# A change to a kernel

A Trainium2 kernel in raw Bass. Each change is traced through the code before it is run; then its result is given, and at the end why.

## The inputs

From the reference program:

~~~python
D_MODEL = 2048
BATCH = 1
SEQ = 256
DEPTH = 2
N_MIXERS = 2
N_MLA_LAYERS = (DEPTH + 1) // 2
N_SB_LAYERS = DEPTH // 2
MLA_HEADS = 16
Q_LORA_RANK = 512
KV_LORA_RANK = 512
QK_NOPE_DIM = 128
QK_ROPE_DIM = 64
V_HEAD_DIM = 128
ROPE_THETA = 10000.0
SB_HEADS = 16
SB_HEAD_DIM = 128
D_FF = ((8 * D_MODEL + 3 * 256 - 1) // (3 * 256)) * 256
Q_BLOCK = 128
RMS_EPS = 1e-6
kernel_name = "hybrid_mla_stickbreaking_trunk"
_drawn_inputs = setup_inputs
def setup_inputs(seed: int = 0) -> dict:
    key = jax.random.key(seed)
    ks = jax.random.split(key, 16)
    def dense(k, shape):
        return jax.random.normal(k, shape, jnp.float32) * (shape[-2] ** -0.5)
    def gain(k, shape):
        return 1.0 + 0.02 * jax.random.normal(k, shape, jnp.float32)
    x = jax.random.normal(ks[0], (BATCH, SEQ, D_MODEL), jnp.float32)
    positions = jnp.broadcast_to(jnp.arange(SEQ, dtype=jnp.int32), (BATCH, SEQ))
    return {
        "x": x,
        "positions": positions,
        "attn_norm": gain(ks[1], (DEPTH, D_MODEL)),
        "mla_w_in": dense(ks[2], (N_MLA_LAYERS, D_MODEL, Q_LORA_RANK + KV_LORA_RANK + QK_ROPE_DIM)),
        "mla_q_norm": gain(ks[3], (N_MLA_LAYERS, Q_LORA_RANK)),
        "mla_kv_norm": gain(ks[4], (N_MLA_LAYERS, KV_LORA_RANK)),
        "mla_w_uq": dense(ks[5], (N_MLA_LAYERS, Q_LORA_RANK, MLA_HEADS * (QK_NOPE_DIM + QK_ROPE_DIM))),
        "mla_w_ukv": dense(ks[6], (N_MLA_LAYERS, KV_LORA_RANK, MLA_HEADS * (QK_NOPE_DIM + V_HEAD_DIM))),
        "mla_w_o": dense(ks[7], (N_MLA_LAYERS, MLA_HEADS * V_HEAD_DIM, D_MODEL)),
        "sb_w_in": dense(ks[8], (N_SB_LAYERS, D_MODEL, 3 * SB_HEADS * SB_HEAD_DIM)),
        "sb_w_o": dense(ks[9], (N_SB_LAYERS, SB_HEADS * SB_HEAD_DIM, D_MODEL)),
        "ffn_norm": gain(ks[10], (DEPTH, D_MODEL)),
        "ffn_w_gate_up": dense(ks[11], (DEPTH, D_MODEL, 2 * D_FF)),
        "ffn_w_down": dense(ks[12], (DEPTH, D_FF, D_MODEL)),
        "final_norm": gain(ks[13], (D_MODEL,)),
    }
def setup_inputs(seed=0):
    import zlib
    import numpy as np
    out = dict(_drawn_inputs(seed))
    spreads = {}
    factors = {'attn_norm': 3.774,
     'mla_q_norm': 8.0,
     'mla_kv_norm': 8.0,
     'ffn_norm': 2.836,
     'final_norm': 2.764}
    for name, (base, spread) in spreads.items():
        noise = np.random.default_rng([zlib.crc32(name.encode()), seed]).standard_normal(out[name].shape)
        drawn = base * np.exp(spread * noise) if base else spread * noise
        out[name] = __import__('jax').numpy.asarray(drawn.astype(out[name].dtype))
    for name, factor in factors.items():
        out[name] = (out[name] * factor).astype(out[name].dtype)
    return out
~~~

## The kernel

This version passes the check below. Parts that the changes do not touch are left out, as marked.

~~~python
from contextlib import ExitStack
import numpy as np
import concourse.bass as bass
from concourse import mybir
F32 = mybir.dt.float32
F32R = mybir.dt.float32r
BF16 = mybir.dt.bfloat16
I32 = mybir.dt.int32
ACT = mybir.ActivationFunctionType
ALU = mybir.AluOpType
AX_X = mybir.AxisListType.X
P = 128
M = 2
D = 2048
KD = D // P
LORA = 512
KL = LORA // P
NOPE, ROPE, VD = 128, 64, 128
HEADS, GH = 16, 4
GROUPS = HEADS // GH
FF = 5632
KF = FF // P
CW = 512
PAIRS = FF // CW
HW = 1024
RAW, CUT = 8, 4
# ... lines 27 to 33 left out
class Body:
    def __init__(self, name, n, iters=1, slot0=0):
        self.name, self.n, self.iters, self.slot0 = name, n, iters, slot0
    def raw(self, j):
        return (self.slot0 + j) % RAW
    def cut(self, j):
        return (self.slot0 + j) % CUT
class Stream:
    def __init__(self, bodies):
        self.bodies = bodies
# ... lines 44 to 72 left out
    def number(self, b, it, j):
        return it * b.n + (b.base + j)
    def landed(self, b, it, j):
        return it * (16 * b.per[b.raw(j)]) + 16 * (b.fills[b.raw(j)] + j // RAW + 1)
def trunk(nc, x, positions, attn_norm, mla_w_in, mla_q_norm, mla_kv_norm, mla_w_uq, mla_w_ukv,
          mla_w_o, sb_w_in, sb_w_o, ffn_norm, ffn_w_gate_up, ffn_w_down, final_norm, inv_freq, out):
    bodies = {
# ... lines 80 to 86 stand in the diff
        "down1a": Body("down1a", 44), "down1b": Body("down1b", 44),
    }
    st = Stream(list(bodies.values()))
    def rows(w, k, n, c0, cols):
        return w[k * P:(k + n) * P, bass.ds(c0, cols)].rearrange("(t p) c -> p t c", p=P)
# ... lines 92 to 99 stand in the diff
                return rows(w_uq, 0, KL, (it + g) * HQ + 256 * j, 256)
# ... lines 101 to 118 stand in the diff
        "down1a": src_down(ffn_w_down[1], 0), "down1b": src_down(ffn_w_down[1], 2),
    }
    with ExitStack() as ctx:
# ... lines 122 to 130 left out
        def sem(name):
            return ctx.enter_context(nc.semaphore(name))
        h = sb("h", [P, M, D], F32)
        xt_hi = sb("xt_hi", [P, KD, M * P], F32R)
        xt_lo = sb("xt_lo", [P, KD, M * P], F32R)
        gfin = at("gfin", [P, D], F32, top[0] - size([P, KD, M * P], F32R))
        w_raw = sb("w_raw", [P, RAW, HW], F32)
        w_hi = sb("w_hi", [P, CUT, HW], F32R)
        w_lo = sb("w_lo", [P, CUT, HW], F32R)
        area = (top[0] + 63) // 64 * 64
        hid_hi = sb("hid_hi", [P, KF, M * P], F32R)
        hid_lo = sb("hid_lo", [P, KF, M * P], F32R)
# ... lines 143 to 148 left out
        ot_hi = part("ot_hi", [P, HEADS, M * P], F32R)
        ot_lo = part("ot_lo", [P, HEADS, M * P], F32R)
        qkt = part("qkt", [P, GH, 2, M * P], F32)
        pb = part("pb", [P, 2, 3 * P], F32)
        pt = part("pt", [P, 2, 3 * P], F32)
        mixer_top = area_top[0]
        ct_hi = part("ct_hi", [P, 2 * KL, M * P], F32R)
# ... lines 156 to 169 left out
        hm = sb("hm", [P, M, CW], F32)
        junk = [t_[:, :, :].rearrange("p m c -> p (m c)").bitcast(BF16) for t_ in (sg, hm)]
        ident = sb("ident", [P, P], F32)
# ... lines 173 to 177 left out
        NG = 4 * KD + 2 * KL
        gain_rows = sb("gain_rows", [NG, P], F32)
        gain = sb("gain", [P, NG], F32)
        pos_i = sb("pos_i", [P, M], I32)
        pos_f = sb("pos_f", [P, M], F32)
        inv_f = sb("inv_f", [P, ROPE // 2], F32)
        ang = sb("ang", [P, M, ROPE // 2], F32)
        turns = sb("turns", [P, M, ROPE // 2], F32)
        red_s = sb("red_s", [P, M, ROPE // 2], F32)
        red_c = sb("red_c", [P, M, ROPE // 2], F32)
        rope_c = sb("rope_c", [P, M, ROPE], F32)
        rope_s = sb("rope_s", [P, M, ROPE], F32)
        r_t1 = sb("r_t1", [P, M, GH, ROPE], F32)
        r_t2 = sb("r_t2", [P, M, GH, ROPE], F32)
        kr = sb("kr", [P, M, ROPE], F32)
        kr_pad = sb("kr_pad", [P, 2, M, P], F32)
# ... lines 194 to 200 left out
        rstd = sb("rstd", [P, M], F32)
        rstd_q = sb("rstd_q", [P, M], F32)
# ... lines 203 to 210 left out
        acc = [[bank(f"acc{a}{m}", [P, CW]) for m in range(M)] for a in range(2)]
        tp = [bank(f"tp{b}", [P, CW]) for b in range(2)]
        sc = bank("sc", [P, CW])
        pv = bank("pv", [P, CW])
        zb = [sc, tp[1]]
        landed = [sem(f"w_landed{s}") for s in range(RAW)]
# ... lines 217 to 223 stand in the diff
        pool_step = sem("pool_step")
        gain_full = sem("gain_full")
        gain_done = sem("gain_done")
        acc_free = [[sem(f"acc{a}{m}_free") for m in range(M)] for a in range(2)]
        tp_full = [sem(f"tp{b}_full") for b in range(2)]
        tp_free = [sem(f"tp{b}_free") for b in range(2)]
# ... lines 230 to 236 left out
        rope_ready = sem("rope_ready")
        angles_done = sem("angles_done")
        sin_done = sem("sin_done")
        pos_landed = sem("pos_landed")
        kr_step = sem("kr_step")
        kr_done = sem("kr_done")
# ... lines 243 to 257 left out
        pv_free = sem("pv_free")
# ... lines 259 to 265 left out
        a_done = sem("a_masked")
# ... lines 267 to 278 stand in the diff
                    if j in b.raw_gap:
                        sp.wait_ge(lo_done, st.number(b, it, j) - b.raw_gap[j])
# ... lines 281 to 286 stand in the diff
                else:
# ... lines 288 to 297 left out
        def _(pool):
# ... lines 299 to 311 left out
            pool.affine_select(out=strict[:, :], in_=strict[:, :], compare_op=ALU.is_gt, fill=0.0,
# ... lines 313 to 319 stand in the diff
        ACC0["gu0"], ACC1["gu0"] = ACC0["wo0"] + 2, ACC1["wo0"] + 2
# ... lines 321 to 323 left out
        ACC0["gu1"], ACC1["gu1"] = ACC0["wo1"] + 2, ACC1["wo1"] + 2
# ... lines 325 to 331 stand in the diff
        TP0["sb"], TP1["sb"] = TP0["pair0"] + PAIRS, TP1["pair0"] + PAIRS
# ... lines 333 to 340 left out
        N_ATTN0, N_Q, N_KV, N_FFN0, N_ATTN1, N_FFN1, N_FINAL = range(7)
        @block.tensor
        def _(pe):
# ... lines 344 to 359 left out
            def turn(b, before, tiles):
                if not (isinstance(before, int) and before == 0):
                    pe.wait_ge(tp_free[b], before)
                for n, tile in enumerate(tiles):
                    mm = pe.transpose(tp[b][:, n * P:(n + 1) * P], tile, ident[:, :])
                mm.then_inc(tp_full[b], 1)
            def tiles_of(src, k):
                return [src[:, m, kk * P:(kk + 1) * P] for kk in (k, k + 1) for m in range(M)]
# ... lines 368 to 374 stand in the diff
            def turned_h(phase, u):
                pe.wait_ge(tp_free[u % 2], (TP0, TP1)[u % 2][phase] + u // 2 + 1)
# ... lines 377 to 412 left out
            def mla_attention(g, j):
# ... lines 414 to 417 left out
                if j == 0:
# ... lines 419 to 430 stand in the diff
                    q_k(3)
# ... lines 432 to 446 left out
            def mla_group(b, it, g, before):
                a0, a1 = g * 2 + ACC0["mla"], g * 2 + ACC1["mla"]
                for j in range(3):
                    products(b, it, j, j // 2, ct_hi, ct_lo, 0, KL, 256, c0=256 * (j % 2), first=True,
                             last=True, free=(a0, None, a1)[j])
                    before(j)
# ... lines 453 to 471 stand in the diff
                        turn_h(nxt, j - 12)
# ... lines 473 to 481 left out
            def turn_pair(layer, c, u):
                if u == 0:
                    for m in range(M):
                        pe.wait_ge(acc_free[1][m], c + (ACC1[f"gu{layer}"] + 1))
                turn(u, c + (TP0, TP1)[u][f"pair{layer}"], tiles_of(hm, 2 * u))
            def ffn(layer):
# ... lines 488 to 490 left out
                for j in range(8, 16):
                    products(first, 0, j, 1, xt_hi, xt_lo, 2 * (j % 8), 2, CW, first=j == 8, last=j == 15,
# ... lines 493 to 510 stand in the diff
                if j == 0:
                    for m in range(M):
                        pe.wait_ge(acc_free[0][m], g * 2 + ACC0["sb"] + 2)
# ... lines 514 to 541 left out
                              skip_group_check=True).then_inc(logw_full, 1)
# ... lines 543 to 576 stand in the diff
            with pe.Fori(0, GROUPS - 1) as it:
                mla_group(bodies["mla"], it, it + 1, lambda j: mla_attention(it, j))
# ... lines 579 to 592 stand in the diff
            project_out(bodies["wo1b"], "wo1", None, HEADS, "gu1")
            ffn(1)
        @block.scalar
        def _(act):
            def cut(target):
                if target is None:
                    return
                b, it, j = target
                act.wait_ge(landed[b.raw(j)], st.landed(b, it, j))
                if j in b.cut_gap:
                    act.wait_ge(half_used, st.number(b, it, j) - b.cut_gap[j])
                act.activation(w_hi[:, b.cut(j), :], w_raw[:, b.raw(j), :], ACT.Copy).then_inc(hi_done, 1)
# ... lines 605 to 615 left out
            def chunk_full(b, it, j):
                act.wait_ge(half_used, st.number(b, it, j) + 1)
            def turned_hi(u, count, thi, dst, gains):
                act.wait_ge(tp_full[u], count)
                if gains is None:
                    act.activation(dst, tp[u][:, :].rearrange("p (t c) -> p t c", t=2), ACT.Copy)\
                       .then_inc(t_hi_done, 1)
                else:
                    act.activation(dst[:, 0, :], tp[u][:, 0:M * P], ACT.Copy, scale=gain[:, gains:gains + 1])
                    act.activation(dst[:, 1, :], tp[u][:, M * P:], ACT.Copy,
                                   scale=gain[:, gains + 1:gains + 2]).then_inc(t_hi_done, 1)
            def turned_h(phase, u, g0):
                turned_hi(u % 2, (TP0, TP1)[u % 2][phase] + u // 2 + 1, None,
                          xt_hi[:, 2 * u:2 * u + 2, :], g0 + 2 * u)
            def squares(src, scratch, halves=range(M)):
                for m in halves:
                    act.activation(scratch[m], src[:, m, :], ACT.Square, accum_out=ssq[:, m:m + 1])\
                       .then_inc(ssq_done, 1)
# ... lines 634 to 640 left out
            def phase_start(phase, norm, g0, j):
                if j + 2 < 8:
                    turned_h(phase, j + 2, g0)
# ... lines 644 to 651 stand in the diff
                                act.wait_ge(acc_free[1][m], ACC1[phase])
                    squares(h, junk, [j - 5])
# ... lines 654 to 680 stand in the diff
# ... lines 681 to 684 left out
                if j == 8:
                    act.wait_ge(acc_free[0][0], 1)
                    act.wait_ge(acc_free[0][1], 1)
# ... lines 688 to 709 stand in the diff
                    act.wait_ge(tp_full[(x_ + 1) % 2], (v1, v0)[x_ % 2] + (1, 2, 2, 3)[x_])
                    act.activation(qkt[:, x_, :, :], tp[(x_ + 1) % 2][:, :].rearrange("p (s c) -> p s c", s=2),
                                   ACT.Copy).then_inc(tp_free[(x_ + 1) % 2], 1)
# ... lines 713 to 740 left out
            def mla_take(b, it, j, g):
# ... lines 742 to 748 left out
                if j in (4, 6):
                    a = (j - 4) // 2
                    chunk_full(b, it, j)
                    act.activation(kvg[:, 0, 2 * a:2 * a + 2, :].rearrange("p h c -> p (h c)"),
                                   acc[a][0][:, :], ACT.Copy, scale=rstd_kv[:, 0:1])\
# ... lines 754 to 764 stand in the diff
                mla_take(b, it, j, 0)
            def side_mla(b, it, j):
                mla_attention(it, j, lambda: mla_take(b, it, 2, it + 1))
                if j != 2:
# ... lines 769 to 776 stand in the diff
# ... lines 777 to 784 left out
            def hidden_hi(layer, c, u):
                turned_hi(u, c + ((TP0, TP1)[u][f"pair{layer}"] + 1), None,
                          hid_hi[:, bass.ds(c * 4 + 2 * u, 2), :], None)
            def ffn(layer):
# ... lines 789 to 795 left out
                def side_gu(b, it, j):
                    if j in (1, 2):
                        hidden_hi(layer, it, j - 1)
                    if j == 7:
# ... lines 800 to 807 stand in the diff
                if j < 4:
                    act.wait_ge(tp_full[0], g * GH + (TP0["sba"] + j + 1))
# ... lines 810 to 824 left out
                if 0 <= x_ < GH:
# ... lines 826 to 833 stand in the diff
# ... lines 834 to 845 left out
# ... lines 846 to 855 stand in the diff
            run("wo1b", first_turns(1))
# ... lines 857 to 862 stand in the diff
                        for m in range(M):
                            act.wait_ge(acc_free[a][m], (ACC0, ACC1)[a]["down1"] + n // 2 + 1)
# ... lines 865 to 881 left out
        def _(dve):
# ... lines 883 to 887 left out
            def cut(target):
                if target is None:
                    return
                b, it, j = target
                dve.wait_ge(hi_done, st.number(b, it, j) + 1)
                dve.tensor_tensor(w_lo[:, b.cut(j), :], w_raw[:, b.raw(j), :], w_hi[:, b.cut(j), :].bitcast(F32),
                                  ALU.subtract).then_inc(lo_done, 1)
# ... lines 895 to 905 left out
            def chunk_full(b, it, j):
                dve.wait_ge(half_used, st.number(b, it, j) + 1)
# ... lines 908 to 919 left out
            def turned_h(phase, u, g0):
                turned_lo(u % 2, THI[phase] + u + 1, xt_lo[:, 2 * u:2 * u + 2, :], xt_hi[:, 2 * u:2 * u + 2, :],
                          g0 + 2 * u)
            def mean_square(norm, width):
                dve.wait_ge(ssq_done, M * (norm + 1))
                dve.tensor_scalar(ms[:, :], ssq[:, :], 1.0 / width, EPS, ALU.mult, ALU.add).then_inc(ms_done, 1)
            def refine(norm, out_):
                dve.wait_ge(y0_done, norm + 1)
                if norm:
                    dve.wait_ge(rstd_done, norm)
                chain(dve.tensor_tensor(nt[:, :], y0[:, :], y0[:, :], ALU.mult))
                chain(dve.tensor_tensor(nt[:, :], nt[:, :], ms[:, :], ALU.mult))
                chain(dve.tensor_scalar(nt[:, :], nt[:, :], -0.5, 1.5, ALU.mult, ALU.add))
                dve.tensor_tensor(out_[:, :], y0[:, :], nt[:, :], ALU.mult).then_inc(rstd_done, 1)
            def phase_start(phase, norm, g0, j):
# ... lines 935 to 938 left out
# ... lines 939 to 950 stand in the diff
# ... lines 951 to 981 left out
            def side_win(b, it, j):
                phase_start("win", N_ATTN0, G_ATTN[0], j)
                if j == 7:
                    chunk_full(b, it, j)
                    dve.wait_ge(rstd_done, N_ATTN0 + 1)
                    dve.tensor_scalar(sg[:, 1, :], acc[0][1][:, :], rstd[:, 1:2], None, ALU.mult)\
                       .then_inc(acc_free[0][1], 1)
                if j == 8:
# ... lines 990 to 1018 stand in the diff
                                  ALU.subtract).then_inc(pv_free, 1)
# ... lines 1020 to 1069 left out
            def mla_take(b, it, j, g):
                if j == 2:
                    chunk_full(b, it, j)
                    q_ = qg[:, 1, :, :].rearrange("p h c -> p (h c)")
                    dve.tensor_scalar(q_[:, 0:CW], acc[0][1][:, :], rstd_q[:, 1:2], None, ALU.mult)\
# ... lines 1075 to 1081 stand in the diff
                        qr = qg[:, m, :, NOPE:NOPE + ROPE]
                        turn_by_angles(qr, m, GH, q_step, g * 6 + 3 * m, [qrg[:, m, :, :]], q_rope)
                if j in (4, 6):
                    a = (j - 4) // 2
                    chunk_full(b, it, j)
                    dve.tensor_scalar(kvg[:, 1, 2 * a:2 * a + 2, :].rearrange("p h c -> p (h c)"),
                                      acc[a][1][:, :], rstd_kv[:, 1:2], None, ALU.mult)\
                       .then_inc(acc_free[a][1], 1)
            def side_mla0(b, it, j):
# ... lines 1091 to 1098 stand in the diff
                if j == 2:
                    dve.wait_ge(tp_full[0], it * 5 + (TP0["mla"] + 3))
# ... lines 1101 to 1104 left out
            def add_chunk(b, it, j, a, n):
                chunk_full(b, it, j)
                cols = bass.ds(n * CW, CW)
                for m in range(M):
                    dve.tensor_tensor(h[:, m, cols], acc[a][m][:, :], h[:, m, cols], ALU.add)\
# ... lines 1110 to 1124 stand in the diff
                for m in range(M):
                    dve.wait_ge(acc_free[0][m], c + (ACC0[f"gu{layer}"] + 1))
# ... lines 1127 to 1129 left out
            def hidden_lo(layer, c, u):
                k = bass.ds(c * 4 + 2 * u, 2)
                turned_lo(u, c * 2 + (THI[f"pair{layer}"] + u + 1), hid_lo[:, k, :], hid_hi[:, k, :], None)
            def ffn(layer):
# ... lines 1134 to 1140 left out
                def side_gu(b, it, j):
                    if j in (1, 2):
                        hidden_lo(layer, it, j - 1)
                    if j == 15:
# ... lines 1145 to 1152 stand in the diff
                def diagonal(t_):
# ... lines 1154 to 1168 left out
                if 0 <= x_ < GH:
                    dve.wait_ge(a_exp_done, head(x_) + 1)
                    w_ = diagonal(pt[:, x_ % 2, :])
# ... lines 1172 to 1179 stand in the diff
                       .then_inc(acc_free[c % 2][1], 1)
# ... lines 1181 to 1199 left out
                wo_adds(0)(b, it, j)
# ... lines 1201 to 1215 stand in the diff
                    dve.wait_ge(gfin_landed, 16)
                    dve.wait_ge(ssq_done, M * N_FINAL + M * (n + 1))
# ... lines 1218 to 1224 stand in the diff
            dve.tensor_scalar(ms[:, :], ssq[:, :], 1.0 / D, EPS, ALU.mult, ALU.add).then_inc(ms_done, 1)
# ... lines 1226 to 1248 left out
~~~

## The check

Each version is built for the chip and then run in the instruction-level simulator with its race detector on. The run must end, and the outputs must be finite and agree with the reference within bounds. A version can fail by a data race, a semaphore race, a deadlock, NaN or inf, wrong values, a read of memory that it has not written, or a refusal by the build. The simulator fills memory that was never written with NaN and refuses most reads of bytes that still belong to an earlier tile.

## Change 1, to the kernel above

~~~diff
--- before.py
+++ after.py
@@ -80,7 +80,8 @@
         "win": Body("win", 17, slot0=7),
         "mla0": Body("mla0", 7), "mla": Body("mla", 7, GROUPS - 1),
         "wo0a": Body("wo0a", 16), "wo0b": Body("wo0b", 16),
-        "gu0a": Body("gu0a", 16), "gu0": Body("gu0", 16, PAIRS - 1), "down0": Body("down0", 44, 2),
+        "gu0a": Body("gu0a", 16), "gu0": Body("gu0", 16, PAIRS - 1),
+        "down0a": Body("down0a", 44), "down0b": Body("down0b", 44),
         "sb0": Body("sb0", 24), "sb": Body("sb", 24, GROUPS - 1),
         "wo1a": Body("wo1a", 16), "wo1b": Body("wo1b", 16),
         "gu1a": Body("gu1a", 16), "gu1": Body("gu1", 16, PAIRS - 1),
@@ -92,8 +93,14 @@
     w_in, w_uq, w_ukv = mla_w_in[0], mla_w_uq[0], mla_w_ukv[0]
     HQ = GH * (NOPE + ROPE)
     HKV = GH * (NOPE + VD)
+    KR_HALF = 12
+    WIN = [(0, k) for k in range(8)] + [(1, k) for k in range(8)]
+    WIN.insert(KR_HALF, (2, 0))
+    WO = [(0, k) for k in range(7)] + [(1, 0), (0, 7)] + [(1, k) for k in range(1, 8)]
+    SB = [(0, k) for k in range(8)] + [(1, 0)] + [(2, k) for k in range(8)] + [(1, k) for k in range(1, 8)]
     def src_win(it, j):
-        return rows(w_in, 2 * (j % 8), 2, CW * (j // 8), CW) if j < 16 else rows(w_in, 0, KD, 2 * LORA, ROPE)
+        c, k = WIN[j]
+        return rows(w_in, 2 * k, 2, CW * c, CW) if c < 2 else rows(w_in, 0, KD, 2 * LORA, ROPE)
     def src_mla(g):
         def src(it, j):
             if j < 3:
@@ -101,18 +108,18 @@
             return rows(w_ukv, 2 * ((j - 3) % 2), 2, (it + g) * HKV + CW * ((j - 3) // 2), CW)
         return src
     def src_wo(w, n):
-        return lambda it, j: rows(w, 2 * (j % 8), 2, CW * (n + j // 8), CW)
+        return lambda it, j: rows(w, 2 * WO[j][1], 2, CW * (n + WO[j][0]), CW)
     def src_gu(w, c):
         return lambda it, j: rows(w, 2 * (j % 8), 2, (it + c) * CW + FF * (j // 8), CW)
     def src_down(w, c):
         return lambda it, j: rows(w, 2 * (j % 22), 2, (2 * it + c + j // 22) * CW, CW)
     def src_sb(g):
-        return lambda it, j: rows(sb_w_in[0], 2 * (j % 8), 2, (it + g) * CW + D * (j // 8), CW)
+        return lambda it, j: rows(sb_w_in[0], 2 * SB[j][1], 2, (it + g) * CW + D * SB[j][0], CW)
     source = {
         "win": src_win, "mla0": src_mla(0), "mla": src_mla(1),
         "wo0a": src_wo(mla_w_o[0], 0), "wo0b": src_wo(mla_w_o[0], 2),
         "gu0a": src_gu(ffn_w_gate_up[0], 0), "gu0": src_gu(ffn_w_gate_up[0], 1),
-        "down0": src_down(ffn_w_down[0], 0),
+        "down0a": src_down(ffn_w_down[0], 0), "down0b": src_down(ffn_w_down[0], 2),
         "sb0": src_sb(0), "sb": src_sb(1),
         "wo1a": src_wo(sb_w_o[0], 0), "wo1b": src_wo(sb_w_o[0], 2),
         "gu1a": src_gu(ffn_w_gate_up[1], 0), "gu1": src_gu(ffn_w_gate_up[1], 1),
@@ -217,7 +224,8 @@
         hi_done = sem("w_hi_done")
         lo_done = sem("w_lo_done")
         half_used = sem("w_half_used")
-        x_landed = [sem(f"x_landed{c}") for c in range(2)]
+        x_landed = [sem(f"x_landed{c}") for c in range(D // CW)]
+        attn_gains_landed = sem("attn_gains_landed")
         small_landed = sem("small_landed")
         gfin_landed = sem("gfin_landed")
         consts_done = sem("consts_done")
@@ -267,12 +275,15 @@
         out_stored = sem("out_stored")
         G_ATTN, G_FFN, G_Q, G_KV = (0, KD), (2 * KD, 3 * KD), 4 * KD, 4 * KD + KL
         block = ctx.enter_context(nc.Block())
+        kr_turned = pt[0:ROPE, 0, 0:M * P]
         x_v = x[0].rearrange("(m p) d -> p m d", p=P)
         out_v = out[0].rearrange("(m p) d -> p m d", p=P)
         @block.sync
         def _(sp):
-            for m in range(M):
-                sp.dma_start(h[:, m, 0:HW], x_v[:, m, 0:HW]).then_inc(x_landed[0], 16)
+            def load_x(c):
+                cols = slice(c * CW, (c + 1) * CW)
+                sp.dma_start(h[:, :, cols], x_v[:, :, cols]).then_inc(x_landed[c], 16)
+            load_x(0)
             def load(b, it):
                 for j in range(b.n):
                     s = b.raw(j)
@@ -281,6 +292,8 @@
                     src = source[b.name](it, j)
                     dst = w_raw[:, s, :].rearrange("p (t c) -> p t c", t=src.shape[1])
                     sp.dma_start(dst, src).then_inc(landed[s], 16)
+                    if b.name == "win" and j in (3, 4):
+                        load_x(j - 1)
             for b in st.bodies:
                 if b.iters == 1:
                     load(b, 0)
@@ -313,7 +326,17 @@
                                base=0, pattern=[[1, P]], channel_multiplier=-1).then_inc(consts_done, 1)
             pool.affine_select(out=neg_tri[:, :], in_=neg_tri[:, :], compare_op=ALU.is_ge, fill=0.0,
                                base=0, pattern=[[-1, P]], channel_multiplier=1).then_inc(consts_done, 1)
-        CONSTS, SMALL = 7, 4
+            pool.dma_start(gain_rows[G_Q:G_Q + KL, :], mla_q_norm.rearrange("l (k p) -> (l k) p", p=P))\
+                .then_inc(small_landed, 16)
+            pool.dma_start(gain_rows[G_KV:G_KV + KL, :], mla_kv_norm.rearrange("l (k p) -> (l k) p", p=P))\
+                .then_inc(small_landed, 16)
+            pool.dma_start(gain_rows[2 * KD:4 * KD, :], ffn_norm.rearrange("l (k p) -> (l k) p", p=P))\
+                .then_inc(small_landed, 16)
+            with nc.allow_non_contiguous_dma(reason="256 positions, once"):
+                pool.dma_start(pos_i[:, :], positions.rearrange("b (m p) -> p (b m)", p=P))\
+                    .then_inc(pos_landed, 16)
+            pool.dma_start(inv_f[:, :], inv_freq.partition_broadcast(P)).then_inc(pos_landed, 16)
+        CONSTS, SMALL = 7, 3
         ACC0 = {"win": 0, "mla": 2}
         ACC1 = {"win": 0, "mla": 1}
         ACC0["wo0"], ACC1["wo0"] = ACC0["mla"] + 2 * GROUPS, ACC1["mla"] + 2 * GROUPS
@@ -325,7 +348,7 @@
         ACC0["down1"], ACC1["down1"] = ACC0["gu1"] + PAIRS, ACC1["gu1"] + PAIRS
         ACC0["end"], ACC1["end"] = ACC0["down1"] + 2, ACC1["down1"] + 2
         UH = KD // 4
-        TP0 = {"win": 0, "lat": UH, "mla": UH + 3}
+        TP0 = {"win": 0, "lat": UH, "mla": UH + 4}
         TP1 = {"win": 0, "lat": UH, "mla": UH + 2}
         TP0["gu0"], TP1["gu0"] = TP0["mla"] + 5 * GROUPS, TP1["mla"] + 4 * GROUPS
         TP0["pair0"], TP1["pair0"] = TP0["gu0"] + UH, TP1["gu0"] + UH
@@ -368,7 +391,7 @@
             def turn_h(phase, u):
                 for m in range(M):
                     if phase == "win":
-                        pe.wait_ge(x_landed[u // 4], 16 * M)
+                        pe.wait_ge(x_landed[u // 2], 16)
                     else:
                         pe.wait_ge(acc_free[u // 2 % 2][m], (ACC0, ACC1)[u // 2 % 2][phase] - 1 + u // 4)
                 turn(u % 2, (TP0, TP1)[u % 2][phase] + u // 2, tiles_of(h, 2 * u))
@@ -419,12 +442,13 @@
                     pe.wait_ge(q_rope, g * 2 + 2)
                     for m in range(M):
                         pe.wait_ge(acc_free[0][m], g * 2 + ACC0["mla"] + 2)
-                        pe.wait_ge(acc_free[1][m], g * 2 + ACC1["mla"] + 2)
                     turn(0, v0, [qrg[:, m, 2 * pr:2 * pr + 2, :].rearrange("p h c -> p (h c)")
                                  for pr in range(2) for m in range(M)])
                     q_k(0)
                 elif j == 1:
                     q_k(1)
+                    for m in range(M):
+                        pe.wait_ge(acc_free[1][m], g * 2 + ACC1["mla"] + 2)
                     q_k(2)
                     mla_scores(g, 0, v0, v1)
                 elif j == 2:
@@ -453,19 +477,18 @@
                 for j in range(3, 7):
                     a, k = (j - 3) // 2, (j - 3) % 2
                     if isinstance(g, int) and g == 0 and j == 3:
-                        pe.wait_ge(tp_free[0], TP0["lat"] + 2)
+                        pe.wait_ge(tp_free[0], TP0["lat"] + 3)
                         pe.wait_ge(tp_free[1], TP1["lat"] + 2)
                     products(b, it, j, a, ct_hi, ct_lo, KL + 2 * k, 2, CW, first=k == 0, last=k == 1,
                              free=(a0 + 1, a1 + 1)[a] if k == 0 else None)
                     before(j)
             def project_out(b, phase, attention, heads0, nxt=None):
                 for j in range(16):
-                    if attention:
-                        if j < 8:
-                            pe.wait_ge(pv_free, heads0 + 2 * j + 2)
-                    products(b, 0, j, j // 8, ot_hi, ot_lo, 2 * (j % 8), 2, CW, first=j % 8 == 0,
-                             last=j % 8 == 7,
-                             free=(ACC0, ACC1)[j // 8][phase] + (0 if attention else 1) if j % 8 == 0 else None)
+                    c, k = WO[j]
+                    if attention and c == 0:
+                        pe.wait_ge(pv_free, heads0 + 2 * k + 2)
+                    products(b, 0, j, c, ot_hi, ot_lo, 2 * k, 2, CW, first=k == 0, last=k == 7,
+                             free=(ACC0, ACC1)[c][phase] + (0 if attention else 1) if k == 0 else None)
                     if attention:
                         attention(j)
                     elif j in (12, 13):
@@ -493,18 +516,20 @@
                              free=ACC1[gu] if j == 8 else None)
                 with pe.Fori(0, PAIRS - 1) as it:
                     gate_up(layer, loop, it, it + 1)
-                turn_pair(layer, PAIRS - 1, 0)
-                turn_pair(layer, PAIRS - 1, 1)
-                down = bodies["down0" if layer == 0 else "down1a"]
                 dn = f"down{layer}"
-                with pe.Fori(0, 2) as it:
+                for it, part in enumerate("ab"):
+                    down = bodies[dn + part]
                     for j in range(44):
                         a, k = j // 22, j % 22
-                        if k == 20:
+                        if k == 20 and j < 22 and part == "a":
                             pe.wait_ge(tp_free[0], TP0[f"pair{layer}"] + PAIRS)
                             pe.wait_ge(tp_free[1], TP1[f"pair{layer}"] + PAIRS)
-                        products(down, it, j, a, hid_hi, hid_lo, 2 * k, 2, CW, first=k == 0, last=k == 21,
+                        products(down, 0, j, a, hid_hi, hid_lo, 2 * k, 2, CW, first=k == 0, last=k == 21,
                                  free=it + (ACC0, ACC1)[a][dn] if k == 0 else None)
+                        if part == "a" and j in (1, 2):
+                            turn_pair(layer, PAIRS - 1, j - 1)
+                        if layer == 0 and part == "b" and j in (40, 41):
+                            turn_h("sb", j - 40)
             def sb_attention(g, j):
                 def head(x_):
                     return g * GH + x_
@@ -543,34 +568,59 @@
             def sb_group(b, it, g, attention):
                 a0, a1 = g * 2 + ACC0["sb"], g + ACC1["sb"]
                 for j in range(24):
-                    c = j // 8
-                    products(b, it, j, c % 2, xt_hi, xt_lo, 2 * (j % 8), 2, CW, first=j % 8 == 0,
-                             last=j % 8 == 7, free=(a0, a1, a0 + 1)[c] if j % 8 == 0 else None)
+                    c, k = SB[j]
+                    products(b, it, j, c % 2, xt_hi, xt_lo, 2 * k, 2, CW, first=k == 0, last=k == 7,
+                             free=(a0, a1, a0 + 1)[c] if k == 0 else None)
                     attention(j)
             pe.wait_ge(consts_done, CONSTS)
-            pe.wait_ge(small_landed, 16 * SMALL)
-            pe.transpose(sc[:, 0:NG], gain_rows[:, :], ident[0:NG, 0:NG]).then_inc(gain_full, 1)
             turn_h("win", 0)
+            pe.wait_ge(attn_gains_landed, 16)
+            pe.transpose(sc[:, 0:2 * KD], gain_rows[0:2 * KD, :], ident[0:2 * KD, 0:2 * KD]).then_inc(gain_full, 1)
             turn_h("win", 1)
             b = bodies["win"]
             first_chunk("win", b, 0)
-            for j in range(8, 16):
-                products(b, 0, j, 1, xt_hi, xt_lo, 2 * (j % 8), 2, CW, first=j == 8, last=j == 15)
-                if j == 9:
+            for j in range(8, b.n):
+                c, k = WIN[j]
+                if j == KR_HALF:
+                    for m in range(M):
+                        pe.wait_ge(acc_free[0][m], 1)
+                    pe.wait_ge(lo_done, st.number(b, 0, j) + 1)
+                    o = acc[0][0][0:ROPE, 0:M * P]
+                    for k in range(KD):
+                        wh = w_hi[:, b.cut(j), k * ROPE:(k + 1) * ROPE]
+                        wl = w_lo[:, b.cut(j), k * ROPE:(k + 1) * ROPE]
+                        pe.matmul(o, wh, xt_hi[:, k, :], start=k == 0, stop=False)
+                        pe.matmul(o, wh, xt_lo[:, k, :], start=False, stop=False)
+                        mm = pe.matmul(o, wl, xt_hi[:, k, :], start=False, stop=k == KD - 1)
+                    mm.then_inc(half_used, 1)
+                else:
+                    products(b, 0, j, c, xt_hi, xt_lo, 2 * k, 2, CW, first=k == 0, last=k == 7)
+                if j == 8:
+                    pe.wait_ge(small_landed, 16 * SMALL)
+                    pe.wait_ge(gain_done, 1)
+                    pe.transpose(sc[:, 0:NG], gain_rows[:, :], ident[0:NG, 0:NG]).then_inc(gain_full, 1)
+                if j == 11:
                     for m in range(M):
                         pe.wait_ge(acc_free[0][m], 1)
                     turn(0, TP0["lat"], tiles_of(sg, 0))
                     turn(1, TP1["lat"], tiles_of(sg, 2))
-            products(b, 0, 16, 0, xt_hi, xt_lo, 0, KD, ROPE, first=True, last=True, free=1)
+                if j == 14:
+                    for m in range(M):
+                        pe.wait_ge(acc_free[0][m], 2)
+                    pe.wait_ge(tp_free[0], TP0["lat"] + 1)
+                    for m in range(M):
+                        mm = pe.transpose(tp[0][:, m * ROPE:(m + 1) * ROPE], kr_turned[:, m * P:(m + 1) * P],
+                                          ident[0:ROPE, 0:ROPE])
+                    mm.then_inc(tp_full[0], 1)
             def latents_and_kr(j):
                 if j == 0:
                     for m in range(M):
                         pe.wait_ge(acc_free[1][m], 1)
-                    turn(0, TP0["lat"] + 1, tiles_of(hm, 0))
+                    turn(0, TP0["lat"] + 2, tiles_of(hm, 0))
                     turn(1, TP1["lat"] + 1, tiles_of(hm, 2))
                 if j == 1:
                     pe.wait_ge(kr_done, M * 2)
-                    turn(0, TP0["lat"] + 2, [kr_pad[:, a, m, :] for a in range(2) for m in range(M)])
+                    turn(0, TP0["lat"] + 3, [kr_pad[:, a, m, :] for a in range(2) for m in range(M)])
             pe.wait_ge(tp_free[0], TP0["lat"] + 1)
             pe.wait_ge(tp_free[1], TP1["lat"] + 1)
             mla_group(bodies["mla0"], 0, 0, latents_and_kr)
@@ -579,14 +629,12 @@
             project_out(bodies["wo0a"], "wo0", lambda j: mla_attention(GROUPS - 1, j), 0)
             project_out(bodies["wo0b"], "wo0", None, 0, "gu0")
             ffn(0)
-            turn_h("sb", 0)
-            turn_h("sb", 1)
             b = bodies["sb0"]
             first_chunk("sb", b, ACC0["sb"])
             for j in range(8, 24):
-                c = j // 8
-                products(b, 0, j, c % 2, xt_hi, xt_lo, 2 * (j % 8), 2, CW, first=j % 8 == 0,
-                         last=j % 8 == 7, free=(0, ACC1["sb"], ACC0["sb"] + 1)[c] if j % 8 == 0 else None)
+                c, k = SB[j]
+                products(b, 0, j, c % 2, xt_hi, xt_lo, 2 * k, 2, CW, first=k == 0, last=k == 7,
+                         free=(0, ACC1["sb"], ACC0["sb"] + 1)[c] if k == 0 else None)
             with pe.Fori(0, GROUPS - 1) as it:
                 sb_group(bodies["sb"], it, it + 1, lambda j: sb_attention(it, j))
             project_out(bodies["wo1a"], "wo1", lambda j: sb_attention(GROUPS - 1, j), HEADS)
@@ -644,8 +692,8 @@
                 if j in (5, 6):
                     if j == 5:
                         if phase == "win":
-                            act.wait_ge(x_landed[0], 16 * M)
-                            act.wait_ge(x_landed[1], 16 * M)
+                            for c in range(D // CW):
+                                act.wait_ge(x_landed[c], 16)
                         else:
                             for m in range(M):
                                 act.wait_ge(acc_free[0][m], ACC0[phase])
@@ -654,27 +702,23 @@
                 if j == 7:
                     root(norm)
             act.dma_start(gain_rows[0:2 * KD, :], attn_norm.rearrange("l (k p) -> (l k) p", p=P))\
-               .then_inc(small_landed, 16)
-            act.dma_start(gain_rows[2 * KD:4 * KD, :], ffn_norm.rearrange("l (k p) -> (l k) p", p=P))\
-               .then_inc(small_landed, 16)
-            act.dma_start(gain_rows[G_Q:G_Q + KL, :], mla_q_norm.rearrange("l (k p) -> (l k) p", p=P))\
-               .then_inc(small_landed, 16)
-            act.dma_start(gain_rows[G_KV:G_KV + KL, :], mla_kv_norm.rearrange("l (k p) -> (l k) p", p=P))\
-               .then_inc(small_landed, 16)
-            for m in range(M):
-                act.dma_start(h[:, m, HW:], x_v[:, m, HW:]).then_inc(x_landed[1], 16)
-            with nc.allow_non_contiguous_dma(reason="256 positions, once"):
-                act.dma_start(pos_i[:, :], positions.rearrange("b (m p) -> p (b m)", p=P))\
-                   .then_inc(pos_landed, 16)
-            act.dma_start(inv_f[:, :], inv_freq.partition_broadcast(P)).then_inc(pos_landed, 16)
+               .then_inc(attn_gains_landed, 16)
+            act.dma_start(h[:, :, CW:2 * CW], x_v[:, :, CW:2 * CW]).then_inc(x_landed[1], 16)
             R2 = ROPE // 2
             act.preload_act_table_set("natural_log_exp_and_others")
             for j in range(LA):
                 cut((bodies["win"], 0, j))
-            act.wait_ge(gain_done, 1)
-            turned_h("win", 0, G_ATTN[0])
-            turned_h("win", 1, G_ATTN[0])
+                if j == 0:
+                    act.wait_ge(gain_done, 1)
+                if j < 2:
+                    turned_h("win", j, G_ATTN[0])
             small_junk = [pb[:, m, :].bitcast(BF16)[:, 0:LORA] for m in range(M)]
+            def sines():
+                act.wait_ge(angles_done, 1)
+                act.activation(rope_s[:, :, R2:], red_s[:, :, :], ACT.Sin).then_inc(sin_done, 1)
+                act.activation(rope_c[:, :, 0:R2], red_c[:, :, :], ACT.Sin).then_inc(sin_done, 1)
+                act.activation(rope_c[:, :, R2:], red_c[:, :, :], ACT.Sin).then_inc(sin_done, 1)
+                act.preload_act_table_set("natural_log_exp_and_others")
             def side_win(b, it, j):
                 phase_start("win", N_ATTN0, G_ATTN[0], j)
                 if j == 7:
@@ -688,22 +732,20 @@
                     squares(sg, small_junk)
                 if j == 9:
                     root(N_Q)
+                if j == 10:
+                    sines()
+                if j == 11:
+                    act.wait_ge(gain_done, 2)
                     turned_hi(0, TP0["lat"] + 1, None, ct_hi[:, 0:2, :], G_Q)
                     turned_hi(1, TP1["lat"] + 1, None, ct_hi[:, 2:4, :], G_Q + 2)
-                if j == 11:
-                    act.wait_ge(angles_done, 1)
-                    act.activation(rope_s[:, :, R2:], red_s[:, :, :], ACT.Sin).then_inc(sin_done, 1)
-                    act.activation(rope_c[:, :, 0:R2], red_c[:, :, :], ACT.Sin).then_inc(sin_done, 1)
-                    act.activation(rope_c[:, :, R2:], red_c[:, :, :], ACT.Sin).then_inc(sin_done, 1)
-                    act.preload_act_table_set("natural_log_exp_and_others")
-                if j == 15:
+                if j == KR_HALF:
+                    chunk_full(b, it, j)
+                    act.activation(kr_turned[:, 0:P], acc[0][0][0:ROPE, 0:P], ACT.Copy)\
+                       .then_inc(acc_free[0][0], 1)
+                if j == 16:
                     chunk_full(b, it, j)
                     act.activation(hm[:, 0, :], acc[1][0][:, :], ACT.Copy, scale=rstd[:, 0:1])\
                        .then_inc(acc_free[1][0], 1)
-                if j == 16:
-                    act.wait_ge(acc_free[1][0], 1)
-                    act.wait_ge(acc_free[1][1], 1)
-                    squares(hm, small_junk)
             def mla_attention(g, j, take_q=lambda: None):
                 v0, v1 = g * 5 + TP0["mla"], g * 4 + TP1["mla"]
                 def q_k(x_):
@@ -754,11 +796,14 @@
                        .then_inc(acc_free[a][0], 1)
             def side_mla0(b, it, j):
                 if j == 0:
+                    turned_hi(0, TP0["lat"] + 3, None, ct_hi[:, 4:6, :], G_KV)
+                    turned_hi(1, TP1["lat"] + 2, None, ct_hi[:, 6:8, :], G_KV + 2)
+                    act.wait_ge(acc_free[1][0], 1)
+                    act.wait_ge(acc_free[1][1], 1)
+                    squares(hm, small_junk)
+                if j == 1:
                     root(N_KV)
-                    turned_hi(0, TP0["lat"] + 2, None, ct_hi[:, 4:6, :], G_KV)
-                    turned_hi(1, TP1["lat"] + 2, None, ct_hi[:, 6:8, :], G_KV + 2)
-                if j == 1:
-                    act.wait_ge(tp_full[0], TP0["lat"] + 3)
+                    act.wait_ge(tp_full[0], TP0["lat"] + 4)
                     act.activation(krt[:, :, :], tp[0][:, :].rearrange("p (s c) -> p s c", s=2), ACT.Copy)\
                        .then_inc(tp_free[0], 1)
                     act.wait_ge(rstd_done, N_KV + 1)
@@ -769,8 +814,6 @@
                     mla_take(b, it, j, it + 1)
             def side_wo0(b, it, j):
                 mla_attention(GROUPS - 1, j)
-            def side_none(b, it, j):
-                pass
             def first_turns(layer):
                 def side(b, it, j):
                     if j in (12, 13):
@@ -800,8 +843,12 @@
                         silu(layer, b, it, it + 1)
                 run(f"gu{layer}a", side_first)
                 run(gu, side_gu)
-                hidden_hi(layer, PAIRS - 1, 0)
-                hidden_hi(layer, PAIRS - 1, 1)
+            def last_pair(layer, j):
+                if j in (1, 2):
+                    hidden_hi(layer, PAIRS - 1, j - 1)
+            def next_turns(b, it, j):
+                if j in (40, 41):
+                    turned_h("sb", j - 40, G_ATTN[1])
             def sb_attention(g, j):
                 def head(x_):
                     return g * GH + x_
@@ -826,8 +873,8 @@
                     act.wait_ge(logw_full, head(x_) + 1)
                     act.activation(pt[:, x_ % 2, :], zb[x_ % 2][:, 0:3 * P], ACT.Exp).then_inc(a_exp_done, 1)
             def sb_take(b, it, j):
-                if j % 8 == 7:
-                    c = j // 8
+                c, k = SB[j]
+                if k == 7:
                     chunk_full(b, it, j)
                     act.activation((sq, sk, sv)[c][:, 0, :], acc[c % 2][0][:, :], ACT.Copy,
                                    scale=(rstd_q, rstd, rstd)[c][:, 0:1]).then_inc(acc_free[c % 2][0], 1)
@@ -846,10 +893,9 @@
             run("wo0a", side_wo0)
             run("wo0b", first_turns(0))
             ffn(0)
-            run("down0", side_none)
+            run("down0a", lambda b, it, j: last_pair(0, j))
             act.preload_act_table_set("natural_log_exp_and_others")
-            turned_h("sb", 0, G_ATTN[1])
-            turned_h("sb", 1, G_ATTN[1])
+            run("down0b", next_turns)
             run("sb0", side_sb0)
             run("sb", side_sb)
             run("wo1a", lambda b, it, j: sb_attention(GROUPS - 1, j))
@@ -857,6 +903,8 @@
             ffn(1)
             def last_squares(n0):
                 def side(b, it, j):
+                    if n0 == 0:
+                        last_pair(1, j)
                     if j % 22 == 21:
                         a = j // 22
                         n = n0 + a
@@ -939,12 +987,13 @@
                 if j == 7:
                     refine(norm, rstd)
             dve.wait_ge(gain_full, 1)
-            dve.tensor_copy(gain[:, :], sc[:, 0:NG]).then_inc(gain_done, 1)
+            dve.tensor_copy(gain[:, 0:2 * KD], sc[:, 0:2 * KD]).then_inc(gain_done, 1)
             for j in range(LA):
                 cut((bodies["win"], 0, j))
-            dve.wait_ge(gain_done, 1)
-            turned_h("win", 0, G_ATTN[0])
-            turned_h("win", 1, G_ATTN[0])
+                if j == 0:
+                    dve.wait_ge(gain_done, 1)
+                if j < 2:
+                    turned_h("win", j, G_ATTN[0])
             R2 = ROPE // 2
             def reduce_angles():
                 TWO_PI = 2.0 * np.pi
@@ -990,29 +1039,37 @@
                     mean_square(N_Q, LORA)
                 if j == 6:
                     reduce_angles()
-                if j == 12:
+                if j == 8:
+                    dve.wait_ge(gain_full, 2)
+                    dve.tensor_copy(gain[:, 2 * KD:], sc[:, 2 * KD:NG]).then_inc(gain_done, 1)
+                if j == 11:
                     dve.wait_ge(sin_done, 3)
                     dve.tensor_scalar(rope_s[:, :, 0:R2], rope_s[:, :, R2:], -1.0, None, ALU.mult)\
                        .then_inc(rope_ready, 1)
                 if j == 9:
+                    refine(N_Q, rstd_q)
+                if j == 11:
+                    dve.wait_ge(gain_done, 2)
                     turned_lo(0, THI["lat"] + 1, ct_lo[:, 0:2, :], ct_hi[:, 0:2, :], G_Q)
                     turned_lo(1, THI["lat"] + 2, ct_lo[:, 2:4, :], ct_hi[:, 2:4, :], G_Q + 2)
-                    refine(N_Q, rstd_q)
-                if j == 15:
+                if j == KR_HALF:
+                    chunk_full(b, it, j)
+                    dve.tensor_copy(kr_turned[:, P:], acc[0][0][0:ROPE, P:M * P]).then_inc(acc_free[0][1], 1)
+                if j == 14:
+                    dve.wait_ge(tp_full[0], TP0["lat"] + 2)
+                    for m in range(M):
+                        ins = dve.tensor_scalar(kr[:, m, :], tp[0][:, m * ROPE:(m + 1) * ROPE], rstd[:, m:m + 1],
+                                                None, ALU.mult)
+                    ins.then_inc(tp_free[0], 1)
+                    dve.wait_ge(rope_ready, 1)
+                    dve.wait_ge(tp_free[0], TP0["lat"] + 2)
+                    for m in range(M):
+                        turn_by_angles(kr[:, m:m + 1, :], m, 1, kr_step, 3 * m,
+                                       [kr_pad[:, 0, m:m + 1, 0:ROPE], kr_pad[:, 1, m:m + 1, ROPE:]], kr_done)
+                if j == 16:
                     chunk_full(b, it, j)
                     dve.tensor_scalar(hm[:, 1, :], acc[1][1][:, :], rstd[:, 1:2], None, ALU.mult)\
                        .then_inc(acc_free[1][1], 1)
-                if j == 16:
-                    mean_square(N_KV, LORA)
-                    chunk_full(b, it, j)
-                    for m in range(M):
-                        dve.tensor_scalar(kr[:, m, :], acc[0][m][:, 0:ROPE], rstd[:, m:m + 1], None, ALU.mult)\
-                           .then_inc(acc_free[0][m], 1)
-                    dve.wait_ge(rope_ready, 1)
-                    for m in range(M):
-                        dve.wait_ge(acc_free[0][m], 2)
-                        turn_by_angles(kr[:, m:m + 1, :], m, 1, kr_step, 3 * m,
-                                       [kr_pad[:, 0, m:m + 1, 0:ROPE], kr_pad[:, 1, m:m + 1, ROPE:]], kr_done)
             def out_lo(head, slot):
                 dve.wait_ge(o_hi_done, head + 1)
                 dve.tensor_tensor(ot_lo[:, slot, :], pv[:, 0:M * P], ot_hi[:, slot, :].bitcast(F32),
@@ -1075,7 +1132,7 @@
                        .then_inc(acc_free[0][1], 1)
                     dve.tensor_scalar(q_[:, CW:], acc[1][1][:, 0:256], rstd_q[:, 1:2], None, ALU.mult)\
                        .then_inc(acc_free[1][1], 1)
-                if j == 3:
+                if j == 5:
                     for m in range(M):
                         dve.wait_ge(acc_free[0][m], g * 2 + ACC0["mla"] + 1)
                         dve.wait_ge(acc_free[1][m], g * 2 + ACC1["mla"] + 1)
@@ -1091,8 +1148,9 @@
                 if j == 0:
                     turned_lo(0, THI["lat"] + 3, ct_lo[:, 4:6, :], ct_hi[:, 4:6, :], G_KV)
                     turned_lo(1, THI["lat"] + 4, ct_lo[:, 6:8, :], ct_hi[:, 6:8, :], G_KV + 2)
+                    mean_square(N_KV, LORA)
+                if j == 1:
                     refine(N_KV, rstd_kv)
-                if j == 1:
                     dve.wait_ge(rstd_done, N_KV + 1)
                 mla_take(b, it, j, 0)
             def side_mla(b, it, j):
@@ -1110,15 +1168,20 @@
                        .then_inc(acc_free[a][m], 1)
             def wo_adds(n, layer=None):
                 def adds(b, it, j):
-                    if j % 8 == 7:
-                        add_chunk(b, it, j, j // 8, n + j // 8)
+                    c, k = WO[j]
+                    if k == 7:
+                        add_chunk(b, it, j, c, n + c)
                     if layer is not None and j in (12, 13):
                         turned_h(f"gu{layer}", j - 12, G_FFN[layer])
                 return adds
-            def down_adds(n):
+            def down_adds(n, layer):
                 def adds(b, it, j):
+                    if n == 0 and j in (1, 2):
+                        hidden_lo(layer, PAIRS - 1, j - 1)
+                    if layer == 0 and n == 2 and j in (40, 41):
+                        turned_h("sb", j - 40, G_ATTN[1])
                     if j % 22 == 21:
-                        add_chunk(b, it, j, j // 22, it * 2 + n + j // 22)
+                        add_chunk(b, it, j, j // 22, n + j // 22)
                 return adds
             def times_up(layer, b, it, c):
                 chunk_full(b, it, 15)
@@ -1145,8 +1208,6 @@
                         times_up(layer, b, it, it + 1)
                 run(f"gu{layer}a", side_first)
                 run(gu, side_gu)
-                hidden_lo(layer, PAIRS - 1, 0)
-                hidden_lo(layer, PAIRS - 1, 1)
             def sb_attention(g, j):
                 def head(x_):
                     return g * GH + x_
@@ -1172,8 +1233,8 @@
                     dve.scalar_tensor_tensor(out=w_, in0=w_, scalar=BIG, in1=keep, op0=ALU.min, op1=ALU.mult)\
                        .then_inc(a_done, 1)
             def sb_take(b, it, j):
-                if j % 8 == 7:
-                    c = j // 8
+                c, k = SB[j]
+                if k == 7:
                     chunk_full(b, it, j)
                     dve.tensor_scalar((sq, sk, sv)[c][:, 1, :], acc[c % 2][1][:, :],
                                       (rstd_q, rstd, rstd)[c][:, 1:2], None, ALU.mult)\
@@ -1201,15 +1262,14 @@
             run("wo0a", side_wo0)
             run("wo0b", wo_adds(2, 0))
             ffn(0)
-            run("down0", down_adds(0))
-            turned_h("sb", 0, G_ATTN[1])
-            turned_h("sb", 1, G_ATTN[1])
+            run("down0a", down_adds(0, 0))
+            run("down0b", down_adds(2, 0))
             run("sb0", side_sb0)
             run("sb", side_sb)
             run("wo1a", side_wo1)
             run("wo1b", wo_adds(2, 1))
             ffn(1)
-            run("down1a", down_adds(0))
+            run("down1a", down_adds(0, 1))
             def side_last(b, it, j):
                 if j in (1, 2, 25):
                     n = {1: 0, 2: 1, 25: 2}[j]
@@ -1218,7 +1278,7 @@
                     c = slice(n * CW, (n + 1) * CW)
                     for m in range(M):
                         dve.tensor_tensor(h[:, m, c], h[:, m, c], gfin[:, c], ALU.mult).then_inc(gained, 1)
-                down_adds(2)(b, it, j)
+                down_adds(2, 1)(b, it, j)
             run("down1b", side_last)
             dve.wait_ge(ssq_done, M * N_FINAL + M * (D // CW))
             chain(dve.tensor_reduce(ssq[:, :], ssq_part[:, :, :], AX_X, ALU.add))
~~~

### Trace

1. Hunks in order.
- `down0` splits into `down0a`, `down0b`; tables `WIN`, `WO`, `SB` reorder the weight pieces.
- `x_landed` becomes four semaphores; `attn_gains_landed` and the view `kr_turned = pt[0:64, 0, 0:256]` are new.
- SP loads x chunks 0, 2, 3; Pool issues three gain DMAs and two position DMAs; `SMALL` = 3; `TP0["mla"]` = UH + 4.
- PE: the `acc_free[1]` wait moves to j = 1 of `mla_attention`; `project_out` and `sb_group` follow the tables; `turn_pair` and `turn_h("sb")` move into the down loops; two gain transposes into `sc`; a transposed kr product in `acc[0][0]`, turned back through `tp[0]`.
- ACT and DVE: the matching moves of `turned_*`, `sines`, `squares(hm)`, `root`, `refine`, kr, q rope (j = 3 to 5), `last_pair`, `next_turns`, `down_adds`.

2. x loads. `x_landed[0]`, `[2]`, `[3]` get one SP DMA each (j = 3 gives chunk 2, j = 4 chunk 3), and `[1]` gets one ACT DMA. `turn_h("win", u)` reads columns 256u..256u+255, which is chunk u // 2, and waits for 16 on that semaphore. The `win` body has one iteration, so each load runs once.

3. Gains. The first transpose waits on `attn_gains_landed` and writes `sc[:, 0:32]`. The second waits on `small_landed >= 48`, the total of all three DMAs, and on `gain_done >= 1`, so DVE's read of `sc` has finished. DVE copies columns 32..71, disjoint from the attention gains being read. Both `G_Q` readers wait on `gain_done >= 2`.

4. `tp[0]` counts, UH = 4. PE raises `tp_full[0]` to 4 with the win turns, 5 with `sg` (j = 11), 6 with kr (j = 14, after `tp_free[0] >= 5`), 7 with `hm` (after free 6), 8 with `kr_pad` (after free 7). ACT waits for 5, 7, 8 and DVE for 6. `krt` brings `tp_free[0]` to 8 = `TP0["mla"]`. The wait `TP0["lat"] + 3` = 7 in `mla_group` is the `hm` release. These agree.

5. The wait before `mla0` stays `tp_free[0] >= TP0["lat"] + 1` = 5, the `sg` release that covers `ct[:, 0:2]`. It still names the right event.

6. `WIN` order: j = 0..7 is chunk 0, j = 8..11 is (1,0)..(1,3), j = 12 is kr, j = 13..16 is (1,4)..(1,7). Chunk 1 closes at j = 16, where ACT and DVE now take `hm`. The kr piece is 16 × 64 = 1024 columns, one slot.

7. The kr product at j = 12. Stationary `wh` is [128, 64], moving `xt_hi[:, k, :]` is [128, 256], the output `o` is [64, 256] fp32 in the bank of `acc[0][0]`. `start` is set only on the first matmul, and the open chunk 1 group lives in the `acc[1]` banks. PE waits `acc_free[0][m] >= 1`, so the `sg` readers are finished. The last matmul raises `half_used` to number(12) + 1.

8. Who reads that bank? ACT at `KR_HALF`: `chunk_full(b, it, j)`, then `act.activation(kr_turned[:, 0:P], acc[0][0][0:ROPE, 0:P], ACT.Copy)`. DVE at `KR_HALF`: `chunk_full(b, it, j)`, then `dve.tensor_copy(kr_turned[:, P:], acc[0][0][0:ROPE, P:M * P])`. Both index `acc[0][0]`, one bank, partitions 0..63, so quadrants 0 and 1. Everywhere else ACT takes `acc[a][0]` and DVE `acc[a][1]`, two banks.

9. Does any wait order the two reads? Both are released by the same `half_used` value. ACT's read increments `acc_free[0][0]` to 2 and DVE's `acc_free[0][1]` to 2. The printed waits for the value 2 are PE's, at j = 14 and after; DVE's former `wait_ge(acc_free[0][m], 2)` is removed.

10. Could an indirect chain order them? DVE's preceding waits are `t_hi_done` for ACT's j = 11 work and `hi_done` in `cut`. The `run` loop with its lookahead `LA` is left out. A `hi_done` increment orders DVE's j = 12 read only if ACT issued that cut after its own j = 12 side. Both engines cut LA pieces up front, so at step j both cut piece j + LA, in the same position relative to the side. DVE before its side 12 has waited at most for the cut that ACT issues before its side 12. ACT's cut waits only on `landed` and `half_used`; the last cut before its side 12 is of piece 15, which reuses the slot of piece 11, whose product comes before the kr product. No chain runs either way.

11. The Trainium skill, "PSUM — Partial Sum Buffer", states that two different engines on one bank and quadrant at once collide, a ScalarE read against a VectorE read included, even on disjoint columns. The two reads start on the same signal, so this is an unordered PSUM bank access.

12. `kr_turned` itself. ACT writes columns 0..127, DVE 128..255 of `pt[0:64, 0]`; PE reads them after `acc_free[0][m] >= 2`. The transposes of [64, 128] with `ident[0:64, 0:64]` give [128, 64] each. Later writers of `pt` come behind PE's attention. DVE's `kr` readers wait `tp_free[0] >= 6`, carried on the last of the two scalings.

13. `squares(hm)` at mla0 j = 0 follows ACT's waits on `acc_free[1][m] >= 1`; DVE's `mean_square(N_KV)` follows at j = 0, `root` and `refine` at j = 1. PE's `hm` turn at j = 0 needs only `acc_free[1]`, so no cycle forms.

14. `WO`: (1,0) at j = 7, (0,7) at j = 8, (1,7) at j = 15. DVE adds at j = 8 and 15. The `pv_free` wait for 16 heads falls at j = 8, and (1,7) follows it on PE. `SB`: chunk ends at j = 7, 16 (c = 2), 23 (c = 1). `acc_free[0]` gets two increments a group and `acc_free[1]` one, matching `a0`, `a0 + 1`, `a1`. The rest of `sb_attention`, which must wait for `sk` and guard the earlier write of `sv`, is left out.

15. Down loops. The last pair fills `hid` k = 40..43, first read at piece k = 20 of `down a`, behind the `tp_free` waits; the turns happen at j = 1, 2. `turn_h("sb", 0/1)` at j = 40, 41 of `down0b` waits `acc_free[0] >= ACC0["sb"] - 1`, the add of chunk 0 in `down0a`. `xt` is no longer read by then.

16. q rope at DVE j = 5 waits for `acc_free >= g*2 + 1`; by then later increments exist, but they come in order from ACT. Whether `kvg` slots 2, 3 are first read at `q_k(2)` lies in lines left out.

17. Weighing. The counts in steps 2 to 7 and 12 to 16 agree and show no deadlock or shape fault. The fault of steps 8 to 11 comes early, at j = 12 of `win`, and lacks an ordering on every schedule. The forecast is a data race in the form of a PSUM bank conflict between ACT and DVE on `acc[0][0]`.

Verdict before the run: it fails with a data race (chance of passing: 14 in 100).

### Result

The version failed with a data race.

~~~text
PsumBankConflict: PSUM bank conflict (core 0): Activation READ(acc00) and the earlier DVE READ(acc00) both use PSUM bank 0, partitions 0-31, and nothing orders them: the earlier instruction is DVE instruction #64 and engine Activation is only synchronized with DVE instructions through #51.
Prior Instruction I-9559 : DVE TensorCopy wait:S[w_half_used]>=13 out=[dt.float32@pt_62_set+128:[[768, 64], [1, 128]]] in=[dt.float32@acc00_set+128:[[512, 64], [1, 128]]]  update:S[acc01_free]++1
Current Instruction I-7576 : ACT Activation wait:S[w_half_used]>=13 out=[dt.float32@pt_62_set:[[768, 64], [1, 128]]] in=[dt.float32@acc00_set:[[512, 64], [1, 128]], 0, 1, 0] func=ActivationFunctionType.Copy  update:S[acc00_free]++1
~~~

## Trying a fix

Steps 8 to 11 found this fault: I-7576 (ACT, kr columns 0..127) and I-9559 (DVE, columns 128..255) both wait only for w_half_used >= 13. DVE needs ACT's acc00_free count of 2. Reordered SB pieces likely also leave sk unguarded, since v now precedes k.

~~~diff
--- before.py
+++ after.py
@@ -537,4 +537,5 @@
                     for m in range(M):
                         pe.wait_ge(acc_free[0][m], g * 2 + ACC0["sb"] + 2)
+                        pe.wait_ge(acc_free[1][m], g + ACC1["sb"] + 1)
                         pe.wait_ge(acc_free[1][m], g + ACC1["sb"] + 1)
                 if j < 4:
@@ -1055,4 +1056,5 @@
                 if j == KR_HALF:
                     chunk_full(b, it, j)
+                    dve.wait_ge(acc_free[0][0], 2)
                     dve.tensor_copy(kr_turned[:, P:], acc[0][0][0:ROPE, P:M * P]).then_inc(acc_free[0][1], 1)
                 if j == 14:
~~~

ACT raises acc_free[0][0] to 2 only after its kr read, and that read waits for no DVE work of j = 12, so the pair is ordered without a cycle. The added PE wait counts one acc_free[1] increment per group, made at j = 23 before the next body's attention, so it can be met; it may duplicate a left-out wait. No count changes. The main risk is a second race in the moved mla or sb work that the early stop hid. Chance of passing: 72 in 100.

The patched version passed the check.

The run confirms that the patched version has no race the check can see; it was not run on a chip. The DVE wait cures the fault and gives up only the overlap of the two kr reads; it also makes DVE's `chunk_full(b, it, j)` there redundant. The added PE wait repeats the next line of the patch's own context, `pe.wait_ge(acc_free[1][m], g + ACC1["sb"] + 1)`, which already stood there before the patch. So the try was wrong that the reordered pieces likely leave `sk` unguarded: the added line changes no order and can be dropped.

## Why change 1 failed

The Trainium skill, "PSUM — Partial Sum Buffer", gives the rule that two engines must not use one bank and quadrant at once, reads on disjoint columns included; the checker's message faults these two reads because both use PSUM bank 0, partitions 0-31, and nothing orders them. Before the change DVE alone took kr, from `acc[0][m]` for both m, so no second reader needed ordering.

On a chip, overlapping reads would raise `PSUM_COLLISION` and mostly return wrong data, by that page; not run.

The trace in hindsight. Steps 8 to 11 decided it. Step 8 says "Everywhere else ACT takes `acc[a][0]` and DVE `acc[a][1]`": `add_chunk` has DVE read `acc[a][m]` for both m. Step 10 rested on the left-out `run` loop; the message settles it, ACT being synchronized with DVE only through #51 while the read is #64. Step 10's list of DVE's waits leaves out `sin_done` at j = 11, which is for ACT's j = 10 work. Step 13 says PE's `hm` turn "needs only `acc_free[1]`": `turn` also waits for `tp_free[0] >= 6` and `tp_free[1] >= 5`, as step 4 has it for `tp[0]`; still no cycle forms. Step 16 gives the q rope wait as `g*2 + 1`: the code adds `ACC0["mla"]` or `ACC1["mla"]`, so it is g*2 + 3 and g*2 + 2, and the m = 1 increments come from DVE, not from ACT. Steps 14 and 16 left `sb_attention` and `q_k(2)` open. The patched version keeps the `q_k(2)` lines and the check accepts them; for `sk`, the context of the patch shows that `sb_attention` already waited for `acc_free[1][m]` to reach `g + ACC1["sb"] + 1`.

To carry over. When two engines, such as ScalarE and VectorE, use one PSUM bank in the same quadrant, even on disjoint columns, check that one access is ordered after the other's completion, by a direct wait or through a chain of waits. A shared wait on the matmul orders neither against the other.
